# A change to a kernel

A Trainium2 kernel in Tile. Each change is traced through the code before it is run; then its result is given, and at the end why.

## The inputs

From the reference program:

~~~python
D_MODEL = 2048
BATCH = 1
SEQ = 256
DEPTH = 1
N_MEM = 256
MLSTM_WIDTH = D_MODEL // 2
MLSTM_HEADS = 4
MLSTM_HEAD_DIM = MLSTM_WIDTH // MLSTM_HEADS
MLSTM_CHUNK = 64
CONV_WIDTH = 4
ATTN_WIDTH = D_MODEL - MLSTM_WIDTH
ATTN_HEAD_DIM = 128
ATTN_HEADS = ATTN_WIDTH // ATTN_HEAD_DIM
DILATED_PATTERNS = ((128, 1), (512, 4), (2048, 16))
ATTN_BLOCK = 128
REL_BUCKETS = 32
REL_MAX_DISTANCE = 2048
XATTN_HEADS = 4
XATTN_HEAD_DIM = D_MODEL // XATTN_HEADS
FFN_HIDDEN = -(-8 * D_MODEL // (3 * 256)) * 256
DEEPNORM_ALPHA = (2 * DEPTH) ** 0.25
DEEPNORM_BETA = (8 * DEPTH) ** -0.25
LN_EPS = 1e-5
IN_SPLITS = (MLSTM_WIDTH, MLSTM_WIDTH, MLSTM_WIDTH, MLSTM_WIDTH, MLSTM_HEADS, MLSTM_HEADS,
             ATTN_WIDTH, ATTN_WIDTH, ATTN_WIDTH)
IN_WIDTH = sum(IN_SPLITS)
kernel_name = "hymba_mlstm_dilated_attn_deepnorm"
_drawn_inputs = setup_inputs
def setup_inputs(seed: int = 0) -> dict:
    key = jax.random.key(seed)
    ks = jax.random.split(key, 24)
    nrm = lambda k, shape, scale: jax.random.normal(k, shape, jnp.float32) * scale
    beta = DEEPNORM_BETA
    col_scales = (1.0, 1.0, beta, 1.0, 1.0, 1.0, 1.0, 1.0, beta)
    col_scale = jnp.concatenate([jnp.full((n,), s, jnp.float32) for n, s in zip(IN_SPLITS, col_scales)])
    x = nrm(ks[0], (BATCH, SEQ, D_MODEL), 1.0)
    mem = nrm(ks[1], (BATCH, N_MEM, D_MODEL), 1.0)
    w_in = nrm(ks[2], (DEPTH, D_MODEL, IN_WIDTH), D_MODEL ** -0.5) * col_scale
    forget_init = jnp.tile(jnp.linspace(3.0, 6.0, MLSTM_HEADS, dtype=jnp.float32)[None], (DEPTH, 1))
    gate_b = jnp.concatenate([nrm(ks[3], (DEPTH, MLSTM_HEADS), 0.1),
                              forget_init + nrm(ks[4], (DEPTH, MLSTM_HEADS), 0.1)], axis=-1)
    conv_w = nrm(ks[5], (DEPTH, CONV_WIDTH, 2 * MLSTM_WIDTH), CONV_WIDTH ** -0.5)
    conv_b = nrm(ks[6], (DEPTH, 2 * MLSTM_WIDTH), 0.02)
    mh_g = 1.0 + nrm(ks[7], (DEPTH, MLSTM_WIDTH), 0.02)
    rel_bias = nrm(ks[8], (REL_BUCKETS, ATTN_HEADS), 0.5)
    w_out = nrm(ks[9], (DEPTH, D_MODEL, D_MODEL), D_MODEL ** -0.5) * beta
    xq = nrm(ks[10], (DEPTH, D_MODEL, D_MODEL), D_MODEL ** -0.5)
    xk = nrm(ks[11], (DEPTH, D_MODEL, D_MODEL), D_MODEL ** -0.5)
    xv = nrm(ks[12], (DEPTH, D_MODEL, D_MODEL), D_MODEL ** -0.5) * beta
    xo = nrm(ks[13], (DEPTH, D_MODEL, D_MODEL), D_MODEL ** -0.5) * beta
    w1 = nrm(ks[14], (DEPTH, D_MODEL, FFN_HIDDEN), D_MODEL ** -0.5)
    w3 = nrm(ks[15], (DEPTH, D_MODEL, FFN_HIDDEN), D_MODEL ** -0.5)
    w2 = nrm(ks[16], (DEPTH, FFN_HIDDEN, D_MODEL), FFN_HIDDEN ** -0.5) * beta
    ln_g = 1.0 + nrm(ks[17], (DEPTH, 3, D_MODEL), 0.02)
    ln_b = nrm(ks[18], (DEPTH, 3, D_MODEL), 0.02)
    return {"x": x, "mem": mem, "w_in": w_in, "gate_b": gate_b, "conv_w": conv_w, "conv_b": conv_b,
            "mh_g": mh_g, "rel_bias": rel_bias, "w_out": w_out, "xq": xq, "xk": xk, "xv": xv,
            "xo": xo, "w1": w1, "w3": w3, "w2": w2, "ln_g": ln_g, "ln_b": ln_b}
def setup_inputs(seed=0):
    import zlib
    import numpy as np
    out = dict(_drawn_inputs(seed))
    spreads = {}
    factors = {'conv_b': 8.0, 'mh_g': 8.0, 'rel_bias': 3.089}
    for name, (base, spread) in spreads.items():
        noise = np.random.default_rng([zlib.crc32(name.encode()), seed]).standard_normal(out[name].shape)
        drawn = base * np.exp(spread * noise) if base else spread * noise
        out[name] = __import__('jax').numpy.asarray(drawn.astype(out[name].dtype))
    for name, factor in factors.items():
        out[name] = (out[name] * factor).astype(out[name].dtype)
    return out
~~~

## The kernel

This version passes the check below. Parts that the changes do not touch are left out, as marked.

~~~python
import math
from contextlib import ExitStack
import numpy as np
import concourse.bass as bass
import concourse.tile as tile
from concourse import mybir
from concourse._compat import with_exitstack
from concourse.masks import make_identity
F32 = mybir.dt.float32
F32R = mybir.dt.float32r
ACT = mybir.ActivationFunctionType
ALU = mybir.AluOpType
AX = mybir.AxisListType
PSUM = bass.MemoryType.PSUM
DRAM = bass.MemoryType.DRAM
P = 128
D = 2048
S = 256
KT = D // P
FFN = 5632
HT = FFN // P
MH, MD = 4, 256
AH, AD = 8, 128
XH, XD = 4, 512
BUCKETS = 32
MAX_DIST = 2048
ALPHA = 2.0 ** 0.25
EPS = 1e-5
NEG = -1.0e30
U = 2 * S - 1
W = 1024
NSLOT, RAW, SPLIT = 34, 3, 5
LAG, HEAD, POOLED, LAG2 = 6, 8, 5, 8
WARM = 2
SEVENS = (2, 4, 6, 8, 10, 13, 15, 17)
VALUES = (1, 4, 6)
MIXED = (2, 4, 6)
PLANS = {g: [0, 1, (2,), 3, (4,), 5, (6,), 7] for g in range(2, FFN // 256, 2)} | {2: [0, 1, (2,), 3, (4,), 5, 6, 7]}
PLAN_A = [0, 1, 3, (2,), (4,), 5, (6,), 7, (8,), (10,), 9, 11]
# ... lines 40 to 45 stand in the diff
QM, KM, VM, OM, GI, QA, KA, VA = 0, 1024, 2048, 3072, 4096, 4104, 5128, 6152
QK_GROUPS = [QA, KA, QA + 512, KA + 512, QM, KM, QM + 512, KM + 512]
V_GROUPS = [VA, VM, OM]
@with_exitstack
def decoder_layer(ctx: ExitStack, tc: tile.TileContext, A):
    nc = tc.nc
    V, SC, G, T = nc.vector, nc.scalar, nc.gpsimd, nc.tensor
    CONV = V
    const = ctx.enter_context(tc.tile_pool(name="const", bufs=1))
    up = ctx.enter_context(tc.tile_pool(name="up", bufs=1))
    wp = ctx.enter_context(tc.tile_pool(name="wp", bufs=SPLIT))
    small = ctx.enter_context(tc.tile_pool(name="small", bufs=4))
    pg = ctx.enter_context(tc.tile_pool(name="pg", bufs=5, space=PSUM))
    ps = ctx.enter_context(tc.tile_pool(name="ps", bufs=3, space=PSUM))
    dram = ctx.enter_context(tc.tile_pool(name="dram", bufs=1, space=DRAM))
    free_slots = list(range(NSLOT))
    free_halves = []
    held = {}
    def big(name, dt=F32R):
        i = free_slots.pop(0)
        t = up.tile([P, 1024], dt, tag=f"u{i}", name=name)
        held[id(t)] = (i, t)
        return t
    def slot(name):
        if len(free_halves) < 3 and free_slots:
            t = big(name, F32)
            i, _ = held.pop(id(t))
            pair = {"i": i, "free": 2}
            for c in range(2):
                free_halves.append((t[:, c * 512 : (c + 1) * 512], pair))
        t, pair = free_halves.pop(0)
# ... lines 77 to 79 left out
    def free(*tiles):
        for t in tiles:
            where, _ = held.pop(id(t))
            if isinstance(where, int):
                free_slots.append(where)
                continue
            where["free"] += 1
            if where["free"] == 2:
                free_halves[:] = [x for x in free_halves if x[1] is not where]
                free_slots.append(where["i"])
            else:
                free_halves.append((t, where))
    def bank(name):
        return pg.tile([P, 512], F32, tag="g", name=name)
    def sbank(name):
        return ps.tile([P, 512], F32, tag="s", name=name)
    def as_f32(t):
        return t.bitcast(F32)
    latest = {}
    def split(hi, lo, src):
        SC.copy(hi, src)
        latest["lo"] = V.tensor_tensor(out=lo, in0=src, in1=as_f32(hi), op=ALU.subtract).ins
    def upper_part(hi, lo, src):
        SC.copy(hi, src)
        return lambda: V.tensor_tensor(out=lo, in0=src, in1=as_f32(hi), op=ALU.subtract)
    def split_rows(src, name):
        t = big(name)
        split(t[:, :512], t[:, 512:], src)
        return t
    class Operand:
        def __init__(self, name):
            self.name, self.parts, self.mixed = name, {}, {}
        def views(self, j):
            if j not in self.parts:
                self.parts[j] = big(f"{self.name}{j}")
            v = self.parts[j].rearrange("p (s x t) -> p s x t", s=2, x=2)
            return v[:, :, 0], v[:, :, 1]
        def put(self, j, src):
            split(*self.views(j), src.rearrange("p (s t) -> p s t", s=2))
        def mix(self, j, src):
            d = slot(f"{self.name}d{j}")
            a11, a21, a12, a22 = (src[:, i * P : (i + 1) * P] for i in range(4))
            s1, s3, s2, s4 = (d[:, i * P : (i + 1) * P] for i in range(4))
            V.tensor_tensor(out=s1, in0=a21, in1=a22, op=ALU.subtract)
# ... lines 124 to 128 left out
        def mix_again(self, j):
            r = slot(f"{self.name}r{j}")
            hi, lo = (as_f32(v) for v in self.views(j))
            V.tensor_tensor(out=r.rearrange("p (s t) -> p s t", s=2), in0=hi, in1=lo, op=ALU.add)
            self.mix(j, r)
            free(r)
# ... lines 135 to 141 left out
        def free(self, j):
            free(self.parts.pop(j))
            if j in self.mixed:
                free(self.mixed.pop(j))
        def get(self, kt, x, a=0, n=S):
            at = (kt % 2) * 512 + x * S + a
            return self.parts[kt // 2][:, at : at + n]
# ... lines 149 to 158 left out
    def fetch(src, name):
        def get(b):
            w = wp.tile([P, 2, W], F32, tag="w", name=f"{name}w{b}", bufs=RAW)
            nc.sync.dma_start(out=w, in_=src[b])
            return w
        return get
    def fetch_pair(src, name):
        def get(b):
            w = wp.tile([P, 2, W], F32, tag="w", name=f"{name}w{b}", bufs=RAW)
            for c in range(2):
                nc.sync.dma_start(
                    out=w[:, :, c * 512 : (c + 1) * 512],
                    in_=src[c][b // 2][:, b % 2].rearrange("p (s c) -> p s c", s=2),
                )
            return w
        return get
    def plain(get, b, name, kept=()):
# ... lines 176 to 186 left out
    def weights(src, n, name, load=None):
# ... lines 188 to 223 left out
        banks = token_banks(name)
# ... lines 225 to 238 left out
        V.tensor_tensor(out=t2[:, :512], in0=t[:, :512], in1=q[:, 3], op=ALU.add)
        V.tensor_tensor(out=t2[:, 512:], in0=t2[:, :512], in1=q[:, 2], op=ALU.add)
        for to, x, n in (("P1", w[:, 0], 1), (("P2", "P3"), w[:, 1], 2), (("P5", "P7"), t, 2), (("Q6", "Q4"), t2, 2)):
# ... lines 242 to 248 left out
    def gemm_seven(op, get, nkt, name, plan, early, order=None, kept=range(0), last=False, leave=False, between=None):
        order = order or list(range(nkt))
        of = {i: bank(f"{name}{i}") for i in ("P2", "P3", "Q4", "E", "P1")}
        of |= {i: sbank(f"{name}{i}") for i in ("P5", "P7", "Q6")}
        banks = [[of["P2"], of["P3"]], [of["Q4"], of["E"]]]
# ... lines 254 to 259 left out
        def tile_products(m, n, wh, wl, cols=range(2)):
# ... lines 261 to 268 left out
        behind = []
# ... lines 270 to 292 left out
        def rest():
            for c in range(2):
                for n, wh, wl in behind:
                    yield tile_products(1, n, wh, wl, (c,))
            for n, wh, wl in behind:
                free(wh, wl)
                if last and n % 2:
                    op.free(order[n] // 2)
        if leave:
            return banks, rest()
        for _ in rest():
            pass
        return banks
    class Stream:
        def __init__(self, ahead):
            self.ahead, self.tiles, self.work = ahead, [], {}
        def tile(self, prepare, first, second=None):
            self.tiles.append((prepare, first, second))
            return len(self.tiles) - 1
        def at(self, t, place, f, *args):
            self.work.setdefault((t, place), []).append((f, args))
        def run(self):
            waiting = iter(self.tiles)
            def upper():
                tile = next(waiting, None)
                return tile[0]() if tile else lambda: None
            def do(t, place):
                for f, args in self.work.pop((t, place), ()):
                    f(*args)
            for _ in range(self.ahead):
                upper()()
            for t, (_, first, second) in enumerate(self.tiles):
# ... lines 325 to 334 left out
            for t, place in sorted(self.work):
                do(t, place)
    class Group:
        turns = 0
        def __init__(self, stream, op, get, name, plan, order=None, last=False, kept=()):
            self.op, self.get, self.name, self.last, self.kept, self.behind = op, get, name, last, kept, []
            self.order = order or list(range(2 * len(plan)))
            self.begun, self.w, self.of = set(), {}, None
            self.final = [b for b in plan if isinstance(b, int)][-1]
            self.final7 = [b for b in plan if not isinstance(b, int)][-1][0]
            self.begin = len(stream.tiles)
            for step in plan:
                (self.plain if isinstance(step, int) else self.seven)(stream, step)
            self.end = len(stream.tiles) - 1
        def banks(self):
            return [[self.of[i] for i in pair] for pair in (("P2", "P3"), ("Q4", "E"))]
        def product(self, to, lhsT, rhs, end):
            if self.of is None:
                names = ("P2", "P3", "Q4", "E", "P1")
                n = Group.turns % 5
                Group.turns += 1
                self.of = {i: bank(f"{self.name}{i}") for i in names[n:] + names[:n]}
                self.of |= {i: sbank(f"{self.name}{i}") for i in ("P5", "P7", "Q6")}
            T.matmul(self.of[to], lhsT, rhs, start=to not in self.begun, stop=end)
            self.begun.add(to)
        def plain(self, stream, b):
            for i in range(2):
                n, parts = 2 * b + i, []
                def prepare(i=i, n=n, parts=parts):
                    if i == 0:
                        self.w[b] = self.get(b)
                    if n in self.kept:
                        parts += [big(f"{self.name}{x}{n}") for x in "hl"]
                    else:
                        parts += [wp.tile([P, W], F32R, tag=f"w{x}", name=f"{self.name}{x}{n}") for x in "hl"]
                    return upper_part(*parts, self.w[b][:, i])
                def products(m, cols=range(2), n=n, parts=parts):
                    wh, wl = parts
                    xh, xl = (self.op.get(self.order[n], x, m * P, P) for x in (0, 1))
                    to = (("P2", "P3"), ("Q4", "E"))[m]
                    for c in cols:
                        cs = slice(c * 512, (c + 1) * 512)
                        self.product(to[c], xh, wh[:, cs], False)
# ... lines 378 to 383 stand in the diff
                    stream.tile(prepare, lambda p=products: p(0))
                    self.behind.append(lambda c, p=products: p(1, (c,)))
                else:
                    stream.tile(prepare, lambda p=products: p(0), lambda p=products: p(1))
        def seven(self, stream, step):
            (b,) = step
            j, s = self.order[2 * b] // 2, {}
            def into(parts, x, n=2):
                parts += [wp.tile([P, W], F32R, tag=f"w{i}", name=f"{self.name}{i}{b}") for i in "hl"]
                return upper_part(*(p[:, : 512 * n] for p in parts), x[:, : 512 * n])
            def one(parts):
                s["w"], s["t"] = self.get(b), big(f"{self.name}t{b}", F32)
                s["q"] = s["w"].rearrange("p i (c n) -> p (i c) n", c=2)
# ... lines 397 to 401 left out
            def two(parts):
                s["t2"] = big(f"{self.name}s{b}", F32)
                V.tensor_tensor(out=s["t2"][:, :512], in0=s["t"][:, :512], in1=s["q"][:, 3], op=ALU.add)
                return into(parts, s["w"][:, 1])
            def three(parts):
# ... lines 407 to 412 left out
            for prepare, to in ((one, ("P1",)), (two, ("P2", "P3")), (three, ("P5", "P7")), (four, ("Q6", "Q4"))):
                parts = []
                def products(to=to, parts=parts):
                    wh, wl = parts
                    for i, k in enumerate(to):
                        cs = slice(i * 512, (i + 1) * 512)
# ... lines 419 to 422 left out
                    if self.last and "Q4" in to:
                        self.op.free(j)
                t = stream.tile(lambda f=prepare, p=parts: f(p), products)
            if b == self.final7:
                self.first7 = t
    class FeatureGroup:
        def __init__(self, stream, op, src, name, load=None, last=False):
            self.name, self.rows, self.banks, self.t = name, [], [], {}
            self.op, self.src, self.load, self.last, self.w = op, src, load, last, {}
            self.begin = len(stream.tiles)
            for n in range(KT // 2):
# ... lines 434 to 437 left out
            self.end = len(stream.tiles) - 1
            for j in range(2):
                for c in range(2):
                    stream.at(self.end, 2, self.evacuate, j, c)
# ... lines 442 to 449 left out
        def products(self, n, parts):
# ... lines 451 to 453 left out
            order = [(f, s) for f in range(4) for s in range(2)]
            if n == 0:
                order.sort(key=lambda x: x[1])
            for f, s in order:
                kt, cs = 2 * n + s, slice(s * 512 + f * P, s * 512 + (f + 1) * P)
                end, b = kt == KT - 1, self.banks[f]
                T.matmul(b, wh[:, cs], self.op.both(kt), start=kt == 0, stop=end, skip_group_check=True)
                T.matmul(b[:, :S], wl[:, cs], self.op.get(kt, 0), start=False, stop=end, skip_group_check=True)
# ... lines 462 to 472 left out
    def gemm_features(op, src, name, load=None, last=False):
        banks = [bank(f"{name}b{f}") for f in range(4)]
        for n, wh, wl in weights(src, KT // 2, name, load):
            order = [(f, s) for f in range(4) for s in range(2)]
            if n == 0:
                order.sort(key=lambda x: x[1])
            for f, s in order:
                kt, cs = 2 * n + s, slice(s * 512 + f * P, s * 512 + (f + 1) * P)
                end = kt == KT - 1
# ... lines 482 to 488 left out
    def features(banks, name):
# ... lines 490 to 499 left out
    def turned(rows, j, name):
        pt = sbank(name)
        for s in range(2):
            for m in range(2):
                at = (2 * j + s) * P
                T.transpose(pt[:, s * S + m * P : s * S + (m + 1) * P], rows[m][:, at : at + P], ident)
        return pt
    ident = const.tile([P, P], F32, tag="ident", name="ident")
# ... lines 508 to 515 left out
    for _ in range(WARM):
# ... lines 517 to 522 left out
    def bias_table():
# ... lines 524 to 535 left out
        rows = dram.tile([P, AH * U], F32, tag="rows", name="rows")
# ... lines 537 to 551 left out
    yT = Operand("yT")
    class Head:
        def __init__(self, h, operands, pair):
            self.h, self.operands, self.pair = h, operands, pair
        def scores(self):
            q, k, self.v = self.operands()
            sc = self.sc = sbank(f"sc{self.h}")
            T.matmul(sc[:, :256], q[:, P:], k, start=True, stop=True)
            T.matmul(sc[:, 256:384], q[:, :P], k[:, :P], start=True, stop=True)
        def exponents(self):
# ... lines 562 to 566 left out
            st = self.st = small.tile([P, 6], F32, tag="ast", name=f"ast{self.h}")
# ... lines 568 to 573 left out
        def weigh(self):
            e, st = self.e, self.st
            V.reciprocal(st[:, 4:6], st[:, 2:4])
            for i, cs in enumerate((slice(0, 256), slice(256, 384))):
                V.tensor_scalar(
                    out=e[:, cs], in0=e[:, cs], scalar1=st[:, 4 + i : 5 + i], scalar2=None, op0=ALU.mult
                )
        def turn(self):
            e, pt = self.e, sbank(f"pt{self.h}")
            T.transpose(pt[:, 0:128], e[:, 256:384], ident)
            T.transpose(pt[:, 128:256], e[:, 0:128], ident)
            T.transpose(pt[:, 256:384], e[:, 128:256], ident)
            pT = self.pT = slot(f"apT{self.h}")
            SC.copy(pT[:, :384], pt[:, :384])
            free(e)
        def values(self):
            s, pT, v = self.h % 2, self.pT, self.v
            if s == 0:
                self.pair["po"] = sbank(f"po{self.h}")
            o = self.pair["po"][:, s * S : (s + 1) * S]
            T.matmul(o, v[0], pT[:, :256], start=True, stop=False)
            T.matmul(o[:, P:], v[1], pT[:, 256:384], start=False, stop=True)
            free(pT)
        def take(self):
            if self.h % 2:
                yT.put(4 + self.h // 2, self.pair["po"])
        def place(self, t):
            for dt, where, f in (
                (0, 0, self.scores), (0, 3, self.exponents), (1, 4, self.weigh), (3, 0, self.turn),
                (4, 0, self.values), (4, 4, self.take),
            ):
                mix.at(t + dt, where, f)
# ... lines 606 to 653 left out
            cols = self.cols = const.tile([P, 4, MH], F32, tag="cols", name="cols")
# ... lines 655 to 670 left out
        def place(self, t):
            for dt, where, f in (
                (0, 0, self.products), (1, 3, self.logs), (2, 4, self.shift), (4, 3, self.maxima),
                (6, 0, self.columns),
            ):
                mix.at(t + dt, where, f)
            for h in range(MH):
                mix.at(t + 8 + h, 3, self.exponents, h)
    class Convolved:
        def __init__(self, raw, ft, name):
            self.raw, self.ft, self.name = raw, ft, name
# ... lines 682 to 702 left out
        def place(self, t):
            mix.at(t, 4, self.half, 0)
            mix.at(t + 1, 4, self.half, 1)
            mix.at(t + 2, 3, self.tanh)
            mix.at(t + 2, 4, self.gate)
    class Memory:
        def __init__(self, h, q, k):
            self.h, self.q, self.k = h, q, k
# ... lines 711 to 720 left out
        def weigh(self):
            w, e = slot(f"mw{self.h}"), gates.es[self.h]
            V.scalar_tensor_tensor(
                out=w[:, :384], in0=self.sc[:, :384], scalar=MD ** -0.5 / 4.0, in1=e[:, :384],
                op0=ALU.mult, op1=ALU.mult,
            )
            free(e)
            self.w = w
        def values(self):
            h, w = self.h, self.w
            hb, dn = self.hb, self.dn = sbank(f"mh{h}"), sbank(f"md{h}")
            vh = [vm[r][h // 2][:, h % 2 * MD : (h % 2 + 1) * MD] for r in range(2)]
            steps = ((0, 0, 0), (1, 0, S), (1, 1, P))
            for n, (m, r, at) in enumerate(steps):
                for o, x in ((hb[:, m * MD : (m + 1) * MD], vh[r]), (dn[:, m : m + 1], ones)):
                    T.matmul(o, w[:, at : at + P], x, start=n == 0, stop=n != 1, skip_group_check=True)
            free(w)
# ... lines 738 to 764 left out
        def turn(self):
            pt = self.pt = sbank(f"mpt{self.h}")
# ... lines 767 to 773 left out
        def take(self):
            yT.put(self.h, self.pt)
        def place(self, t):
            for dt, where, f in (
                (0, 0, self.scores), (0, 4, self.weigh), (2, 0, self.values), (2, 4, self.norm),
                (3, 3, self.scale), (5, 0, self.turn), (5, 4, self.take),
            ):
                mix.at(t + dt, where, f)
# ... lines 782 to 790 left out
    def add(m, g, banks, scale=ALPHA, cols=range(2)):
        for c in cols:
            t = z[m][2 * g + c]
            V.scalar_tensor_tensor(out=t, in0=t, scalar=scale, in1=banks[m][c], op0=ALU.mult, op1=ALU.add)
    def into_z(g, scale):
# ... lines 796 to 809 left out
    def into_rows(rows, name):
# ... lines 811 to 822 left out
    def whole(rows, banks):
        for m in range(2):
            for c in range(2):
                V.tensor_tensor(out=rows[m][c], in0=rows[m][c], in1=banks[m][c], op=ALU.add)
    class Norm:
        def __init__(self, i, name):
            self.name = name
            self.g, self.b = load_row(A["ln_g"][i], name + "g"), load_row(A["ln_b"][i], name + "b")
            self.st = [small.tile([P, 4, 6], F32, tag=f"lst{m}", name=f"{name}st{m}", bufs=2) for m in range(2)]
        def add(self, m, g, banks, stats=True, scale=ALPHA):
            add(m, g, banks, scale)
            if stats:
                for c in (2 * g, 2 * g + 1):
                    self.stats(m, c)
        def stats(self, m, c):
            V.bn_stats(out=self.st[m][:, c], in_=z[m][c])
        def scales(self, m):
            mv = small.tile([P, 2], F32, tag="lmv", name=f"{self.name}mv{m}")
            V.bn_aggr(out=mv, in_=self.st[m].rearrange("p a b -> p (a b)"))
            r = small.tile([P, 2], F32, tag="lr", name=f"{self.name}r{m}")
            V.tensor_scalar(out=r[:, 0:1], in0=mv[:, 1:2], scalar1=EPS, scalar2=None, op0=ALU.add)
            G.tensor_tensor(out=r[:, 1:2], in0=r[:, 0:1], in1=mhalf, op=ALU.pow)
            return mv[:, 0:1], r[:, 1:2]
        def finish(self, m, stats=False):
# ... lines 847 to 849 left out
            mean, scale = self.scales(m)
# ... lines 851 to 861 left out
        def rest(self):
# ... lines 863 to 870 left out
        def end(self):
            free(*self.g, *self.b)
    def turn(m, t, name):
        pt = sbank(name)
        for i in range(4):
            T.transpose(pt[:, i * P : (i + 1) * P], t[:, i * P : (i + 1) * P], ident)
        return pt
    def scaled(pt, j0, cols, name):
        y = slot(name)
        for i in range(4):
            kt = 2 * j0 + i
            SC.activation(
                y[:, i * P : (i + 1) * P], pt[:, i * P : (i + 1) * P], ACT.Identity,
                scale=cols[:, 0, kt : kt + 1], bias=cols[:, 1, kt : kt + 1],
            )
        return y
    def parts_of(op, j0, m, y):
        for j in range(2):
            hi, lo = (x[:, :, m * P : (m + 1) * P] for x in op.views(j0 + j))
# ... lines 890 to 907 left out
    V.tensor_tensor(out=gw2[:, :, 32:40], in0=gw, in1=as_f32(gw2[:, :, :8]), op=ALU.subtract)
    for j in MIXED_X:
        xT.mix_again(j)
    mix, gates = Stream(4), Gates()
    def rows_group(i, plan, rows):
        group = Group(mix, xT, fetch(A["w_v"][i], f"v{i}"), f"v{i}", plan)
        def whole(m, c):
            r = rows[m][c]
            V.tensor_tensor(out=r, in0=r, in1=group.banks()[m][c], op=ALU.add)
        mix.at(group.first7 + EARLY, 4, lambda: into_rows(rows, f"v{i}r")(group.of))
        for m in range(2):
            for c in range(2):
                mix.at(group.end, 1 + m, whole, m, c)
        return group
    def features_group(i, last=False):
        return FeatureGroup(mix, xT, A["w_qk"][i], f"i{i}", last=last)
    def convolve(group, first, x, *starts):
        out = []
        for j, t in enumerate(starts):
            c = Convolved(lambda j=j: group.rows[j], first + 2 * j, f"{x}{j}")
            c.place(t)
            out.append(c)
        return out
    def heads(h0, qk, c, starts):
        for h, t in zip(range(h0, h0 + 4), starts):
# ... lines 933 to 938 left out
            Head(h, operands, pair).place(t)
            if h % 2:
                mix.at(t + 1, 2, lambda j=h % 4 // 2: free(*qk(j)))
# ... lines 942 to 944 left out
    heads(0, lambda j: (qk0[j], qk0[2 + j]), 0, [i2.begin + ATT + 4 * h for h in range(4)])
    gates.place(i2.begin + GATES)
    i4, i5 = features_group(4), features_group(5)
    heads(4, lambda j: (i2.rows[j], i3.rows[j]), 1, [i4.begin + ATT + 4 * h for h in range(4)])
    q0 = convolve(i4, 0, "q", i5.begin + 1, i5.begin + 4)
    v1 = rows_group(1, PLAN_V[1], vm)
    mix.at(i5.end + ATT + 2, 2, lambda: free(*va[0], *va[1]))
    v2 = rows_group(2, PLAN_V[2], gate)
    def load_gates():
        for c in range(2):
            t = slot(f"mg{c}")
            mg.append(t)
            nc.sync.dma_start(out=t, in_=A["mh_g"][c : c + 1, :].to_broadcast([P, 512]))
    def halve_gates():
        for t in mg:
            V.tensor_scalar(out=t, in0=t, scalar1=0.5, scalar2=None, op0=ALU.mult)
    def gated(m, c):
        t = gate[m][c]
        SC.activation(t, t, ACT.Tanh, scale=0.5)
        V.scalar_tensor_tensor(out=t, in0=t, scalar=1.0, in1=mg[c], op0=ALU.add, op1=ALU.mult)
    mix.at(v1.end, 3, load_gates)
    mix.at(v2.begin + 3, 3, halve_gates)
    i6, i7 = features_group(6), features_group(7, last=True)
    for c in range(2):
        for m in range(2):
            mix.at(i6.begin + c, 4, gated, m, c)
    mix.at(i6.begin + 2, 4, lambda: free(*mg))
    k0 = convolve(i5, 8, "k", v1.begin + 1, i6.begin + 1)
    for h in range(2):
        Memory(h, q0[h], k0[h]).place(i6.begin + MEM + 6 * h)
    memT, kx = Operand("mT"), Operand("kx")
    mem_raw = {}
    def fetch_mem(j):
        mem_raw[j] = slot(f"mTraw{j}")
        nc.sync.dma_start(out=mem_raw[j], in_=A["memT"][j])
    def load_mem(j):
        if j in mem_raw:
            memT.put(j, mem_raw[j])
            free(mem_raw.pop(j))
    for j in range(KT // 2):
        mix.at(i7.begin + MEMT + j, 0, fetch_mem, j)
    def keys_group(g):
        group = FeatureGroup(mix, memT, A["xk"][g], f"xk{g}", load_mem)
        def take(j):
            kx.put(2 * g + j, group.rows[j])
            free(group.rows[j])
        for j in range(2):
            mix.at(group.end + 1 + j, 4, take, j)
        return group
    xk0, xk1 = keys_group(0), keys_group(1)
    q1 = convolve(i6, 4, "q", i7.begin + 1, i7.begin + 4)
    k1 = convolve(i7, 12, "k", xk0.begin + 1, xk0.begin + 4)
    for h in range(2):
        Memory(2 + h, q1[h], k1[h]).place(xk0.begin + MEM2 + 5 * h)
    lt, lrow, lp = const.tile([P, 2, KT], F32, tag="lt", name="lt"), [], []
    def load_norm():
        lrow.append(slot("lrow"))
        for i, x in enumerate(("ln_g", "ln_b")):
            nc.sync.dma_start(
                out=lrow[0][:KT, i * P : (i + 1) * P], in_=A[x][1].rearrange("c (i p) -> (c i) p", p=P)
            )
    def turn_norm():
        lp = sbank("ltp")
        for i in range(2):
            T.transpose(lp[:, i * KT : (i + 1) * KT], lrow[0][:KT, i * P : (i + 1) * P], ident[:KT, :KT])
        V.tensor_copy(lt.rearrange("p a k -> p (a k)"), lp[:, : 2 * KT])
        free(lrow[0])
# ... lines 1012 to 1134 stand in the diff
        if n % 2 == 0:
            w0[n // 2] = f0(n // 2)
        if n < POOLED:
            wh, wl = (wp.tile([P, W], F32R, tag=f"w{x}", name=f"f0{x}{n}") for x in "hl")
        else:
            wh, wl = big(f"f0h{n}"), big(f"f0l{n}")
        SC.copy(wh, w0[n // 2][:, n % 2])
        return wh, wl
    def lower(n):
        wh, wl = head[n]
        V.tensor_tensor(out=wl, in0=w0[n // 2][:, n % 2], in1=as_f32(wh), op=ALU.subtract)
    def normal(m, c):
        y = scaled(turns.pop((m, c)), 2 * c, lt, f"x2y{m}{c}")
        p = list(parts_of(x2, 2 * c, m, y))
        for hi, _, v in p:
            SC.copy(hi, v)
        ys[m, c] = y, p
    def normal_low(m, c):
        y, p = ys.pop((m, c))
        for hi, lo, v in p:
            V.tensor_tensor(out=lo, in0=v, in1=as_f32(hi), op=ALU.subtract)
# ... lines 1156 to 1162 stand in the diff
        for n in ns:
            token_products(x2, banks0, m, n, *head[n], False)
    head, turns, ys = {}, {}, {}
    with tc.manual_schedule(engines={mybir.EngineType.PE, mybir.EngineType.DVE, mybir.EngineType.Activation}):
        for n in range(POOLED):
            head[n] = upper(n)
        for n in range(2):
            lower(n)
        step(6)
        for c in range(2):
            add(0, 1, banks, 1.0, (c,))
            ln.stats(0, 2 + c)
        r0 = ln.scales(0)
        add(1, 1, banks, 1.0, (0,))
        ln.stats(1, 2)
        ln.bare(0, r0)
        lower(2)
        step(3)
        for c in range(3):
            turn_in(0, c)
# ... lines 1183 to 1188 left out
        ln.stats(1, 3)
        r1 = ln.scales(1)
        normal_low(0, 1)
        lower(3)
        ln.bare(1, r1)
# ... lines 1194 to 1196 left out
        turn_in(0, 3)
# ... lines 1198 to 1200 left out
        turn_in(1, 0)
# ... lines 1202 to 1206 left out
        turn_in(1, 1)
# ... lines 1208 to 1215 left out
        turn_in(1, 2)
# ... lines 1217 to 1219 left out
        turn_in(1, 3)
# ... lines 1221 to 1225 left out
    hT = Operand("hT")
# ... lines 1227 to 1229 left out
    class Hidden:
        def __init__(self, j, parts, name, rows=None):
            self.j, self.parts, self.name, self.rows, self.hs, self.pt = j, parts, name, rows, {}, {}
        def gated(self, i, m):
            h = self.hs[i, m] = slot(f"{self.name}h{i}{m}")
            g, u = self.parts(m, i)
            SC.activation(h[:, :256], g, ACT.Silu)
            V.tensor_tensor(out=h[:, :256], in0=h[:, :256], in1=u, op=ALU.mult)
            if self.rows:
                free(self.rows[m][i])
        def turn(self, i):
            pt = self.pt[i] = sbank(f"{self.name}p{i}")
# ... lines 1242 to 1248 left out
        def take(self, i):
            j, pt = self.j + i, self.pt.pop(i)
            if j in SEVENS:
                h = self.hs[i] = slot(f"{self.name}t{i}")
                SC.copy(h, pt)
                hT.put(j, h)
            else:
                hT.put(j, pt)
        def mix(self, i):
# ... lines 1258 to 1267 left out
    def hidden_group(g):
        plan = PLANS[g]
        rows, name = [], f"f{g}"
        group = Group(ffn, x2, fetch_pair(A["w13"][g - 2 : g], name), name, plan, last=g == n - 2)
        def whole(m, c):
            r = rows[m][c]
            V.tensor_tensor(out=r, in0=r, in1=group.banks()[m][c], op=ALU.add)
# ... lines 1275 to 1281 left out
    def second_group(c, name, get, plan, order, scale, norm=None, last=False):
        group = Group(ffn, hT, get, name, plan, order, last)
# ... lines 1284 to 1290 left out
        parts = []
# ... lines 1292 to 1302 left out
    rest = ln.rest()
# ... lines 1304 to 1311 left out
    order = list(range(2 * half, HT))
    nkt = len(order)
    norm = {}
    def start_norm():
        norm["l2"] = Norm(2, "l2")
# ... lines 1317 to 1320 left out
    kept = range(nkt - LAG2, nkt)
# ... lines 1322 to 1325 left out
    with tc.manual_schedule(engines={mybir.EngineType.PE, mybir.EngineType.DVE, mybir.EngineType.Activation}):
        ffn.run()
        ln, banks = norm["l2"], final.banks()
# ... lines 1329 to 1338 left out
def _bucket(dist):
    exact = BUCKETS // 2
    d = np.maximum(dist, 1).astype(np.float32)
    big = exact + (
# ... lines 1343 to 1366 left out
def _layout(i):
    w_in = i["w_in"][0]
    wo, w1, w3 = i["w_out"][0], i["w1"][0], i["w3"][0]
    order = list(range(8, 16)) + list(range(8))
    wo = wo.reshape(KT, P, D)[order].reshape(D, D)
# ... lines 1372 to 1399 left out
def kernel(**inputs):
# ... lines 1401 to 1407 left out
    A = {
        k[3:]: nc.dram_tensor(k, a.shape, mybir.dt.from_np(a.dtype), kind="ExternalInput").ap()
# ... lines 1410 to 1416 left out
~~~

## The check

Each version is built for the chip and then run in the instruction-level simulator with its race detector on. The run must end, and the outputs must be finite and agree with the reference within bounds. A version can fail by a data race, a semaphore race, a deadlock, NaN or inf, wrong values, a read of memory that it has not written, or a refusal by the build. The simulator fills memory that was never written with NaN and refuses most reads of bytes that still belong to an earlier tile. Tile gives a tile its slot at its first write; tiles of one tag take their slots in the order in which the code first writes them, while other ready work may be reordered; a deadlock over slots is found when the kernel is built.

## Change 1, to the kernel above

~~~diff
--- before.py
+++ after.py
@@ -40,6 +40,16 @@
 MIXED_X = (2, 4, 6)
 PLAN_V = [[0, 1, (2,), 3, (4,), 5, (6,), 7]] * 3
 ATT, GATES, MEM, MEM2, MEMT = 0, 1, 4, 7, -2
+MIXED_Y, PLAN_WO = (5, 7, 1), [0, 2, (1,), 4, (3,), 6, (5,), 7]
+MIXED_O, PLAN_XO = (1, 3, 5), ([0, 2, 4, (1,), (3,), 6, (5,), 7], [0, (1,), 2, (3,), 4, 5, 6, 7])
+PLAN_XV = ([0, 2, (1,), 3, (4,), 5, (6,), 7], [(1,), 0, (4,), 2, (6,), 3, 5, 7])
+MIX_Y, MIX_M, MIX_O, LN0, X1 = (1, 3, 5), (1, 9, 13), (0, 2, 6), 0, 1
+CROSS = (
+    (1, 4), (2, 4), (4, 0), (4, 3), (4, 4), (5, 4), (6, 4), (7, 0), (7, 4), (9, 0), (9, 4), (10, 0), (10, 4)
+)
+CROSS_LAST = (
+    (0, 4), (0, 4), (2, 0), (2, 3), (1, 4), (3, 3), (3, 4), (4, 0), (4, 4), (6, 0), (6, 4), (7, 0), (7, 4)
+)
 EARLY, GATED, TURN, MIX = 0, 1, 3, 5
 REST = (0, 0, 0, 0, 1, 1, 2, 2, 3, 3, 4, 4, 5, 14, 15, 20, 21)
 MIXING = (0, 0, 22)
@@ -378,6 +388,8 @@
                         self.product(to[c], xh, wl[:, cs], False)
                     for c in cols:
                         self.product(to[c], xl, wh[:, c * 512 : (c + 1) * 512], n == 2 * self.final + 1)
+                    if m and 1 in cols and n in self.kept:
+                        free(*parts)
                     if m and n % 2 and self.last and 1 in cols:
                         self.op.free(self.order[n] // 2)
                 if n in self.kept:
@@ -1012,123 +1024,179 @@
     mix.at(xk0.begin, 3, load_norm)
     mix.at(xk0.begin + 3, 0, turn_norm)
     mix.at(xk1.end, 3, lambda: free(*vm[0], *vm[1], *gate[0], *gate[1]))
-    with tc.manual_schedule(engines={mybir.EngineType.PE, mybir.EngineType.DVE, mybir.EngineType.Activation}):
-        mix.run()
-    free_slots.append(NSLOT)
-    def keys(g):
-        for j, r in enumerate(features(gemm_features(memT, A["xk"][g], f"xk{g}", load_mem), f"xk{g}")):
-            kx.put(2 * g + j, r)
-            free(r)
-    z = [[slot(f"z{m}{c}") for c in range(4)] for m in range(2)]
+    mix.at(xk1.begin, 4, free_slots.append, NSLOT)
+    z, norms = [[None] * 4 for _ in range(2)], {}
+    def load_z():
+        for m in range(2):
+            for c in range(4):
+                if c % 2 == 0:
+                    t = big(f"z{m}{c}", F32)
+                z[m][c] = t[:, c % 2 * 512 : (c % 2 + 1) * 512]
+                nc.sync.dma_start(out=z[m][c], in_=A["x"][m, c])
+    def start_norm(i):
+        norms[i] = Norm(i, f"l{i}")
+    def into_sum(group, g, scale):
+        mix.at(group.first7 + EARLY, 4, lambda: into_z(g, scale)(group.of))
+        if not group.kept:
+            for m in range(2):
+                for c in range(2):
+                    mix.at(group.end, 1 + m, lambda m=m, c=c: add(m, g, group.banks(), 1.0, (c,)))
+    order = list(range(8, 16)) + list(range(8))
+    wo = [
+        Group(mix, yT, fetch(A["w_out"][g], f"wo{g}"), f"wo{g}", PLAN_WO, order, last=g == 1) for g in range(2)
+    ]
+    for g in range(2):
+        into_sum(wo[g], g, ALPHA)
+    for t, j in zip(MIX_Y, MIXED_Y):
+        mix.at(xk1.begin + t, 4, yT.mix_again, j)
+    mix.at(xk1.end, 3, load_z)
+    mix.at(wo[1].begin, 3, start_norm, 0)
+    xk2, xk3 = keys_group(2), keys_group(3)
+    means = {}
+    def scales(m):
+        means[m] = norms[0].scales(m)
+    def centre(m, c):
+        t = z[m][c]
+        V.scalar_tensor_tensor(
+            out=t, in0=t, scalar=means[m][0], in1=norms[0].g[c], op0=ALU.subtract, op1=ALU.mult
+        )
+    def widen(m, c):
+        t = z[m][c]
+        V.scalar_tensor_tensor(
+            out=t, in0=t, scalar=means[m][1], in1=norms[0].b[c], op0=ALU.mult, op1=ALU.add
+        )
+    steps = [(lambda m=m, c=c: norms[0].stats(m, c)) for m in range(2) for c in range(4)]
     for m in range(2):
-        for c in range(4):
-            nc.sync.dma_start(out=z[m][c], in_=A["x"][m, c])
-    order = list(range(8, 16)) + list(range(8))
-    ln = Norm(0, "l0")
-    for j in (5, 7):
-        yT.mix_again(j)
-    for g in range(2):
-        get, plan = fetch(A["w_out"][g], f"wo{g}"), [0, 2, (1,), 4, 5, (3,), 6, 7]
-        banks = gemm_seven(yT, get, KT, f"wo{g}", plan, into_z(g, ALPHA), order, last=g == 1)
+        steps.append(lambda m=m: scales(m))
+    for m in range(2):
+        for f in (centre, widen):
+            steps += [(lambda f=f, m=m, c=c: f(m, c)) for c in range(4)]
+    steps.append(lambda: norms[0].end())
+    for i, f in enumerate(steps):
+        mix.at(xk2.begin + LN0 + i // 2, 4, f)
+    vx, x1 = [[None] * 4 for _ in range(2)], Operand("x1")
+    def values(g, plan):
+        rows = []
+        group = Group(mix, memT, fetch(A["xv"][g], f"xv{g}"), f"xv{g}", plan, last=g == 1)
+        mix.at(group.first7 + EARLY, 4, lambda: into_rows(rows, f"xv{g}r")(group.of))
+        def whole(m, c):
+            r = vx[m][2 * g + c] = rows[m][c]
+            V.tensor_tensor(out=r, in0=r, in1=group.banks()[m][c], op=ALU.add)
         for m in range(2):
-            ln.add(m, g, banks, stats=False, scale=1.0)
-    keys(2)
-    keys(3)
-    for m in range(2):
-        ln.finish(m, stats=True)
-    ln.end()
-    vx, x1 = [[None] * 4 for _ in range(2)], Operand("x1")
-    to_mix = list(VALUES)
-    def mix_next():
-        if to_mix:
-            with tc.issue_after(latest["lo"]):
-                memT.mix_again(to_mix.pop(0))
-    def values(g, plan, between=None):
-        rows = []
-        get = fetch(A["xv"][g], f"xv{g}")
-        banks = gemm_seven(memT, get, KT, f"xv{g}", plan, into_rows(rows, f"xv{g}r"), last=g == 1, between=between)
-        whole(rows, banks)
-        for m in range(2):
-            vx[m][2 * g : 2 * g + 2] = rows[m]
-    def turn_in():
-        while len(x1.parts) < KT // 2 and 2 * len(memT.parts) + len(x1.parts) <= 10:
-            j = len(x1.parts)
-            x1.put(j, turned([z[m][j // 2] for m in range(2)], j % 2, f"x1p{j}"))
-    one, two, three = VALUES
-    values(0, [0, 2, (one,), 3, (two,), 5, (three,), 7], mix_next)
-    values(1, [(one,), 0, (two,), 2, (three,), 3, 5, 7], turn_in)
+            for c in range(2):
+                mix.at(group.end, 1 + m, whole, m, c)
+        return group
+    xv = [values(g, PLAN_XV[g]) for g in range(2)]
+    for t, j in zip(MIX_M, VALUES):
+        mix.at(xk3.begin + t, 4, memT.mix_again, j)
+    pts = {}
+    def turn_x1(j):
+        pts[j] = turned([z[m][j // 2] for m in range(2)], j % 2, f"x1p{j}")
+    def put_x1(j):
+        x1.put(j, pts.pop(j))
+    for j in range(KT // 2):
+        mix.at(xv[1].first7 + X1 + j, 0, turn_x1, j)
+        mix.at(xv[1].first7 + X1 + j, 4, put_x1, j)
     oT, qx = Operand("oT"), Operand("qx")
     scale = XD ** -0.5
-    def cross(h):
-        sc = sbank(f"xs{h}")
-        for i in range(2):
-            o = sc[:, i * S : (i + 1) * S]
-            for n in range(4):
-                kt = 4 * h + n
-                qh, ql = (qx.get(kt, lo, i * P, P) for lo in (0, 1))
-                kh, kl = kx.get(kt, 0), kx.get(kt, 1)
-                T.matmul(o, qh, kh, start=n == 0, stop=False)
-                T.matmul(o, qh, kl, start=False, stop=False)
-                T.matmul(o, ql, kh, start=False, stop=n == 3)
-        st = small.tile([P, 6], F32, tag="xst", name=f"xst{h}")
-        V.tensor_reduce(
-            out=st[:, 0:2], in_=sc.rearrange("p (i m) -> p i m", i=2), axis=AX.X, op=ALU.max, negate=True
-        )
-        V.tensor_scalar(out=st[:, 0:2], in0=st[:, 0:2], scalar1=scale, scalar2=None, op0=ALU.mult)
-        e_t = slot(f"xe{h}")
-        e = e_t.rearrange("p (i m) -> p i m", i=2)
-        for i in range(2):
-            SC.activation(
-                e[:, i], sc[:, i * S : (i + 1) * S], ACT.Exp, bias=st[:, i : i + 1], scale=scale,
-                accum_out=st[:, 2 + i : 3 + i],
+    class Cross:
+        def __init__(self, h, group):
+            self.h, self.group, self.v, self.po = h, group, [], {}
+        def query(self, j):
+            r = self.group.rows[j]
+            qx.put(2 * self.h + j, r)
+            free(r)
+        def scores(self):
+            h = self.h
+            sc = self.sc = sbank(f"xs{h}")
+            for i in range(2):
+                o = sc[:, i * S : (i + 1) * S]
+                for n in range(4):
+                    kt = 4 * h + n
+                    qh, ql = (qx.get(kt, lo, i * P, P) for lo in (0, 1))
+                    kh, kl = kx.get(kt, 0), kx.get(kt, 1)
+                    T.matmul(o, qh, kh, start=n == 0, stop=False)
+                    T.matmul(o, qh, kl, start=False, stop=False)
+                    T.matmul(o, ql, kh, start=False, stop=n == 3)
+            for j in range(2):
+                qx.free(2 * h + j)
+                kx.free(2 * h + j)
+        def exponents(self):
+            sc, st = self.sc, small.tile([P, 6], F32, tag="xst", name=f"xst{self.h}")
+            self.st, self.e = st, slot(f"xe{self.h}")
+            V.tensor_reduce(
+                out=st[:, 0:2], in_=sc.rearrange("p (i m) -> p i m", i=2), axis=AX.X, op=ALU.max, negate=True
             )
-        V.reciprocal(st[:, 4:6], st[:, 2:4])
-        for i in range(2):
-            V.tensor_scalar(
-                out=e[:, i], in0=e[:, i], scalar1=st[:, 4 + i : 5 + i], scalar2=None, op0=ALU.mult
-            )
-        pt = sbank(f"xp{h}")
-        for m in range(2):
+            V.tensor_scalar(out=st[:, 0:2], in0=st[:, 0:2], scalar1=scale, scalar2=None, op0=ALU.mult)
             for i in range(2):
-                T.transpose(
-                    pt[:, m * S + i * P : m * S + (i + 1) * P], e[:, i, m * P : (m + 1) * P], ident
+                SC.activation(
+                    self.e[:, i * S : (i + 1) * S], sc[:, i * S : (i + 1) * S], ACT.Exp, bias=st[:, i : i + 1],
+                    scale=scale, accum_out=st[:, 2 + i : 3 + i],
                 )
-        pT = split_rows(pt, f"xpT{h}")
-        free(e_t)
-        v = [split_rows(vx[m][h], f"vx{m}{h}") for m in range(2)]
-        free(vx[0][h], vx[1][h])
-        for j in range(2):
-            qx.free(2 * h + j)
-            kx.free(2 * h + j)
-        for j in range(2):
-            po = sbank(f"xo{h}{j}")
+        def weigh(self):
+            st = self.st
+            V.reciprocal(st[:, 4:6], st[:, 2:4])
+            for i in range(2):
+                e = self.e[:, i * S : (i + 1) * S]
+                V.tensor_scalar(out=e, in0=e, scalar1=st[:, 4 + i : 5 + i], scalar2=None, op0=ALU.mult)
+        def value(self, m):
+            self.v.append(split_rows(vx[m][self.h], f"vx{m}{self.h}"))
+            free(vx[m][self.h])
+        def turn(self):
+            pt = self.pt = sbank(f"xp{self.h}")
+            for m in range(2):
+                for i in range(2):
+                    T.transpose(
+                        pt[:, m * S + i * P : m * S + (i + 1) * P],
+                        self.e[:, i * S + m * P : i * S + (m + 1) * P], ident,
+                    )
+            free(self.e)
+        def weights(self):
+            self.pT = split_rows(self.pt, f"xpT{self.h}")
+        def values(self, j):
+            po = self.po[j] = sbank(f"xo{self.h}{j}")
             for s in range(2):
                 o = po[:, s * S : (s + 1) * S]
                 ds = slice((2 * j + s) * P, (2 * j + s + 1) * P)
                 for m in range(2):
-                    vh, vl = (v[m][:, x * 512 : (x + 1) * 512][:, ds] for x in (0, 1))
-                    a, b = (pT[:, x * 512 + m * S : x * 512 + (m + 1) * S] for x in (0, 1))
+                    vh, vl = (self.v[m][:, x * 512 : (x + 1) * 512][:, ds] for x in (0, 1))
+                    a, b = (self.pT[:, x * 512 + m * S : x * 512 + (m + 1) * S] for x in (0, 1))
                     T.matmul(o, vh, a, start=m == 0, stop=False)
                     T.matmul(o, vh, b, start=False, stop=False)
                     T.matmul(o, vl, a, start=False, stop=m == 1)
-            oT.put(2 * h + j, po)
-        free(pT, *v)
+            if j:
+                free(self.pT, *self.v)
+        def take(self, j):
+            oT.put(2 * self.h + j, self.po[j])
+        def place(self, t, steps):
+            for (dt, where), f in zip(
+                steps,
+                (
+                    lambda: self.query(0), lambda: self.query(1), self.scores, self.exponents, lambda: self.value(0),
+                    self.weigh, lambda: self.value(1), self.turn, self.weights, lambda: self.values(0),
+                    lambda: self.take(0), lambda: self.values(1), lambda: self.take(1),
+                ),
+            ):
+                mix.at(t + dt, where, f)
+    xq = [FeatureGroup(mix, x1, A["xq"][h], f"xq{h}", last=h == XH - 1) for h in range(XH)]
     for h in range(XH):
-        for j, r in enumerate(features(gemm_features(x1, A["xq"][h], f"xq{h}", last=h == XH - 1), f"xq{h}")):
-            qx.put(2 * h + j, r)
-            free(r)
-        cross(h)
-    ln = Norm(1, "l1")
-    for j in (1, 3):
-        oT.mix_again(j)
-    plan = [0, 2, (1,), 4, (3,), 5, 6, 7]
-    banks = gemm_seven(oT, fetch(A["xo"][0], "xo0"), KT, "xo0", plan, into_z(0, ALPHA))
-    for m in range(2):
-        ln.add(m, 0, banks, scale=1.0)
-    plan, kept = [0, (1,), 2, (3,), 4, 5, 6, 7], range(KT - LAG, KT)
-    banks, behind = gemm_seven(
-        oT, fetch(A["xo"][1], "xo1"), KT, "xo1", plan, into_z(1, ALPHA), None, kept, True, leave=True
-    )
+        Cross(h, xq[h]).place(xq[h].end, CROSS if h < XH - 1 else CROSS_LAST)
+    xo = [
+        Group(
+            mix, oT, fetch(A["xo"][g], f"xo{g}"), f"xo{g}", PLAN_XO[g], last=g == 1,
+            kept=range(KT - LAG, KT) if g else (),
+        )
+        for g in range(2)
+    ]
+    for g in range(2):
+        into_sum(xo[g], g, ALPHA)
+    for t, j in zip(MIX_O, MIXED_O):
+        mix.at(xq[3].begin + t, 4, oT.mix_again, j)
+    mix.at(xq[3].begin, 3, start_norm, 1)
+    with tc.manual_schedule(engines={mybir.EngineType.PE, mybir.EngineType.DVE, mybir.EngineType.Activation}):
+        mix.run()
+    ln, banks = norms[1], xo[1].banks()
+    behind = iter([(lambda f=f, c=c: f(c)) for c in range(2) for f in xo[1].behind])
     x2 = Operand("x2")
     f0, w0 = fetch(A["w13_tokens"], "f0"), {}
     def upper(n):
@@ -1156,7 +1224,7 @@
         free(y)
     def step(n=1):
         for _ in range(n):
-            next(behind, None)
+            next(behind, lambda: None)()
     def turn_in(m, c):
         turns[m, c] = turn(m, z[m][c], f"x2p{m}{c}")
     def head_products(m, *ns):
~~~

### Trace

1. The diff, in order.
   - Constants: `MIXED_Y`, `PLAN_WO`, `MIX_O`, `CROSS`, `CROSS_LAST` and others give plans and stream positions.
   - `Group.plain`: adds `free(*parts)` for kept tiles.
   - The early `mix.run()` goes. Slot 34 is appended at `xk1.begin`.
   - `z` is loaded by `load_z`, in 1024-wide `u` tiles.
   - `w_out`, `xk2`, `xk3`, norm 0, `xv`, the `x1` turn, `xq`, cross attention and `xo` become stream work. They touch the `g` (5) and `s` (3) PSUM tags, `u`, `w`, and small tags `lst0`, `lst1`, `xst`.
   - `behind` becomes an iterator of callables. `step` calls the next one.

2. Kept tiles. `xo[1]` has `kept=range(KT - LAG, KT)`, which is n = 10..15. Its plan ends `4, 5, 6, 7`, so all six are plain tiles. `behind` holds six callables, and the new iterator runs c=0 six times, then c=1 six times. Is a weight freed before its c=0 product? `if m and 1 in cols and n in self.kept` fires only for m=1 and cols (1,), and all c=0 products come before those. The operand free also needs `1 in cols`. Both frees follow the last use, and `step`'s default `lambda: None` is callable. This place closes.

3. `s` banks around the last head. `CROSS_LAST` runs from `xq[3].end` to dt 7. Tile `xq[3].end + 1` is `xo[0].begin`, so dt 7 is the group's index 6. `PLAN_XO[0]` begins `0, 2, 4, (1,)`: six plain tiles at 0..5, then P1 at 6, P2/P3 at 7, P5/P7 at 8. Does an `xo` bank from the cross head still stand when the group takes its three `s` banks? `values(1)` is at dt 7 place 0 and `take(1)` at dt 7 place 4, two tiles before P5 is written. No clash appears there.

4. `z` and the `x1` turn. `load_z` is placed at `xk1.end`, place 3. The first `into_z` is at `wo[0].first7`, well later. `turn_x1` starts at `xv[1].first7 + 1`, after `into_rows` at `first7` place 4. Norm 0 steps: 8 stats, 2 scales, 16 centre/widen and one end make 27, so the last is at `xk2.begin + 13`, before `xv[1]`. Stats for all four c of both m precede `scales`. This is complete for norm 0.

5. Mixing for `w_out` and `xv`. `MIX_Y` puts `yT` 5, 7, 1 at `xk1.begin + 1, 3, 5`. Operands 5 and 7 come from attention heads finished in the `i4`/`i5` groups. Operand 1 is Memory head 1, placed at `i6.begin + 10` with take at +5. All are written earlier. `MIX_M` puts `memT` 1, 4, 6 at `xk3.begin + 1, 9, 13`. All of `memT` was loaded by `xk0`, since `load_mem` skips what has gone. These close.

6. Mixing for `xo`. The lines are `for t, j in zip(MIX_O, MIXED_O): mix.at(xq[3].begin + t, 4, oT.mix_again, j)`, with `MIX_O = (0, 2, 6)` and `MIXED_O = (1, 3, 5)`. Is each `oT` part written before it is mixed? The writer is `take`: `oT.put(2 * self.h + j, self.po[j])`. So part 1 is head 0's second half, part 3 head 1's, part 5 head 2's.

7. Positions. The `xq` groups are built in one comprehension, so `xq[h].end + 1 == xq[h+1].begin`. Head h < 3 uses `CROSS`, whose 13 pairs zip with 13 functions. The last pair, (10, 4), is `take(1)`, and (9, 4) is `take(0)`.
   - Head 0: take(1) is at `xq[0].end + 10` = `xq[1].begin + 9`. The mix of part 1 at `xq[3].begin + 0` is later.
   - Head 1: take(1) is at `xq[2].begin + 9`. With one tile per n and KT // 2 = 8, this is `xq[3].begin + 1`. The mix of part 3 at +2 is later, by one tile.
   - Head 2: take(1) is at `xq[2].end + 10` = `xq[3].begin + 9`. The mix of part 5 is at `xq[3].begin + 6`. The reader comes three tiles before the writer, whatever the number of tiles per group.

8. Could an earlier writer or a guard rescue part 5? `mix_again` calls `self.views(j)`. This finds no `parts[5]` and makes one: `self.parts[j] = big(f"{self.name}{j}")`. No check stands there. The next line is `V.tensor_tensor(out=r..., in0=hi, in1=lo, op=ALU.add)`, reading both halves of a tile nobody has written. `values(1)` of head 2 is at dt 10 too, so even its PSUM source does not exist yet. `Stream.run` works by tile index with `do(t, place)`. Its lines between are partly left out, but the work is keyed by t and +6 precedes +9. The listed engines are under `manual_schedule`, so each issues in its written order, and the data order in the traced program is read before write.

9. Consequence. The slot under `oT5` is a recycled `u` slot, last used by another tile, or one without a writer. The sum would go into `r` and the `mixed` tile that `xo[0]` takes for `(5,)`. The later `put` fills `parts[5]` but does not redo the mix.

10. Norm 1 statistics. The old code ran `ln.add(m, 0, banks, scale=1.0)`, with stats for columns 0 and 1. The new `into_sum` calls the plain `add`, without stats. The tail has `ln.stats(0, 2 + c)`, `ln.stats(1, 2)` and `ln.stats(1, 3)` only. Then `r0 = ln.scales(0)` runs `bn_aggr` over all four column records. Does the new code write columns 0 and 1 anywhere? The steps list uses `norms[0]` only, and `start_norm(1)` writes no statistics. The lines of `into_z` are left out, but they take no norm. So 12 of the 24 floats per partition in `lst0` and in `lst1` are read unwritten. This is a second fault of the same sort, met later.

11. Weighing. Both findings hold on every schedule. The first in program order is the `oT5` read at `xq[3].begin + 6`; the `bn_aggr` read follows after the stream. Each is a read of memory not written under that tile, or of bytes still owned by an earlier tile. The forecast is a read of unwritten or foreign memory.

Verdict before the run: it reads memory that it has not written, or goes out of bounds (chance of passing: 3 in 100).

### Result

The version read memory that it had not written, or went out of bounds.

~~~text
RuntimeError: Attempt to read data for sbuf tensor oT5_6348 (id: 923) accessed memory that's potentially conflicting with
  - x11_5276 (line 76, id: 794)
~~~

## Trying a fix

Steps 6 to 8 found this fault. The message's `oT5_6348` is the tile that `mix_again(5)` creates at `xq[3].begin + 6`; `x11_5276` is part 1 of `x1`, whose bytes it meets. Step 10's missing norm 1 statistics are mended too.

~~~diff
--- before.py
+++ after.py
@@ -44,5 +44,5 @@
 MIXED_O, PLAN_XO = (1, 3, 5), ([0, 2, 4, (1,), (3,), 6, (5,), 7], [0, (1,), 2, (3,), 4, 5, 6, 7])
 PLAN_XV = ([0, 2, (1,), 3, (4,), 5, (6,), 7], [(1,), 0, (4,), 2, (6,), 3, 5, 7])
-MIX_Y, MIX_M, MIX_O, LN0, X1 = (1, 3, 5), (1, 9, 13), (0, 2, 6), 0, 1
+MIX_Y, MIX_M, MIX_O, LN0, X1 = (1, 3, 5), (1, 9, 13), (0, 2, 10), 0, 1
 CROSS = (
     (1, 4), (2, 4), (4, 0), (4, 3), (4, 4), (5, 4), (6, 4), (7, 0), (7, 4), (9, 0), (9, 4), (10, 0), (10, 4)
@@ -1191,4 +1191,7 @@
     for g in range(2):
         into_sum(xo[g], g, ALPHA)
+    for m in range(2):
+        for c in range(2):
+            mix.at(xo[0].end + 1, 4, lambda m=m, c=c: norms[1].stats(m, c))
     for t, j in zip(MIX_O, MIXED_O):
         mix.at(xq[3].begin + t, 4, oT.mix_again, j)
~~~

Head 2 writes part 5 at `xq[3].begin + 9`, so +10 reads it whole. That is index 2 of `xo[0]`, while `(5,)` starts at index 16. The four added statistics run after the last additions into columns 0 and 1 and before `scales`. The half slot and scratch slot move to a time when `x1` has gone, so space is likely ample. The remaining risk is a later fault that the first read hid. Chance of passing: 80 in 100.

The patched version passed the check.

The run confirms the two hunks together: part 5 is mixed after its write, and no later fault showed. Neither hunk was run alone, so the statistics hunk is not proven needed; the patched version was not run on a chip. The patch cures the order, giving up only four tiles of early mixing. By the printed order of `mix.at` calls, +9 would likely serve too. The tile count per group rests on left-out lines.

## Why change 1 failed

The rule that decides is that most reads of a tile before its own first write are refused, this `V.tensor_tensor` read among them; it comes from the stated check and the message. Before the change, `oT.mix_again` was called for 1 and 3 only, after every `cross(h)` had returned.

A chip would be harmed too: by the code the mixed tile would be formed from stale bytes, and the later `put` does not redo it, so the product for `(5,)` would be wrong (not run).

The trace in hindsight. Steps 6 to 8 decided it. The message settles step 9's doubt: the bytes were a recycled slot's, and the message names their earlier tile.

Step 4's "This is complete for norm 0" holds: `LN0 + i // 2` puts stats 0 to 7 at `xk2.begin + 0` to `+ 3`, after `wo[1]`'s sums at `wo[1].end`, and 8 + 2 + 16 + 1 = 27 is right. Step 5 is slightly off in "finished in the `i4`/`i5` groups": head 7 is placed at `i4.begin + 12` and its `take` comes 4 later, which with eight tiles per group is one tile past `i5.end`; its conclusion, that the parts are written before `xk1`, stands.

Step 10's second fault, missing norm 1 statistics for columns 0 and 1, stands in the printed lines. The failing run did not reach it; the patched version supplies them at `xo[0].end + 1`, so no run shows that fault by itself. Steps 7 and 8 lean on left-out lines of `FeatureGroup` and `Stream.run`.

To carry over. When straight-line calls become work placed at stream positions, compute for each operand part the position of its last write and of its first mix, especially where an accessor such as `views` allocates a missing part in silence. Also check that each statistics column aggregated at the end still has a writer.
